# A change to a kernel

A Trainium2 kernel in raw Bass. Each change is traced through the code before it is run; then its result is given, and at the end why.

## The inputs

From the reference program:

~~~python
D_MODEL = 1024
BATCH = 1
SEQ = 512
DEPTH = 1
GRID_W = 64
CTX_LEN = 256
FF_HALF = 2816
F_GROUPS = 4
F_GROUP_DIM = 128
F_WIDTH = F_GROUPS * F_GROUP_DIM
M_HEADS = 4
M_HEAD_DIM = 256
M_WIDTH = M_HEADS * M_HEAD_DIM
CONV_K = 3
CHUNK = 128
N_ADA = 9
EPS = 1e-6
COL_F = 0
COL_Q = COL_F + F_WIDTH
COL_K = COL_Q + M_WIDTH
COL_V = COL_K + M_WIDTH
COL_O = COL_V + M_WIDTH
COL_GATES = COL_O + M_WIDTH
COL_BR = COL_GATES + 4 * M_HEADS
IN_WIDTH = COL_BR + 2 * D_MODEL
DN_HEADS = 8
DN_HEAD_DIM = 128
DN_DIM = DN_HEADS * DN_HEAD_DIM
DN_CHUNK = 64
CONV_WIDTH = 4
SGU_GROUPS = 8
SGU_GROUP_DIM = 128
SGU_DIM = SGU_GROUPS * SGU_GROUP_DIM
SGU_CHUNK = 128
N_GROUPS = 4
EXPERTS_PER_GROUP = 4
N_EXPERTS = N_GROUPS * EXPERTS_PER_GROUP
TOP_K_IN_GROUP = 2
EXPERT_FF = 256
DEEPNORM_ALPHA = (2.0 * DEPTH) ** 0.25
DEEPNORM_BETA = (8.0 * DEPTH) ** -0.25
LN_EPS = 1e-5
NORM_EPS = 1e-6
PROJ_SIZES = (3 * DN_DIM, DN_DIM, DN_HEADS, DN_HEADS, 2 * SGU_DIM, D_MODEL, D_MODEL)
def setup_inputs(seed=0):
    out = dict(first_inputs(seed))
    for name, value in second_inputs(seed + 1).items():
        if name != "x":
            out[name + "_2"] = value
    return out
def setup_inputs(seed=0):
    import zlib
    import numpy as np
    out = dict(_drawn_inputs(seed))
    spreads = {}
    factors = {'conv_b': 36.957,
     'head_g': 2.782,
     'sgu_ln_g_2': 5.486,
     'sgu_ln_b_2': 30.532,
     'router_group_b_2': 6.702,
     'router_expert_b_2': 29.398,
     'ln2_b_2': 2.851,
     'dn_norm_g_2': 2.803,
     'spatial_b_2': 2.76}
    for name, (base, spread) in spreads.items():
        noise = np.random.default_rng([zlib.crc32(name.encode()), seed]).standard_normal(out[name].shape)
        drawn = base * np.exp(spread * noise) if base else spread * noise
        out[name] = __import__('jax').numpy.asarray(drawn.astype(out[name].dtype))
    for name, factor in factors.items():
        out[name] = (out[name] * factor).astype(out[name].dtype)
    return out
~~~

## The kernel

This version passes the check below. Parts that the changes do not touch are left out, as marked.

~~~python
import numpy as np
import concourse.bass as bass
from concourse import mybir
F32 = mybir.dt.float32
F32R = mybir.dt.float32r
ALU = mybir.AluOpType
ACT = mybir.ActivationFunctionType
ds = bass.ds
P = 128
D = 1024
KT = D // P
T = 512
TC = 256
# ... lines 14 to 17 left out
MH = 4
DH = 256
NCH = T // P
NCC = TC // P
DNH = 8
NE = 16
# ... lines 24 to 26 left out
NBLK = 7
NSTAT = 4
EPG = NE // 4
NSTEP = NBLK * EPG
REC = D + 8
RING_RAW, RING_W = 6, 6
# ... lines 33 to 39 left out
TMP = CONST + 4608
MAIN = TMP + 5 * W * 4 + 1024
# ... lines 42 to 46 left out
PARAM_AT = {}
# ... lines 48 to 58 left out
START = {}
# ... lines 60 to 66 left out
class Stage:
    def __init__(self, e, name):
        self.e, self.nc, self.name, self.used = e, e.nc, name, []
    def sem(self, name):
        s = self.nc.alloc_semaphore(f"{self.name}_{name}")
        self.used.append(s)
        return s
# ... lines 74 to 83 left out
def slots(eng, a, b, body, straight=False):
    at = 0
    for name, n, _ in STREAM:
        lo, hi = max(a, at), min(b, at + n)
# ... lines 88 to 103 left out
    sp, e.loaded_upto = (e.loaded_upto, min(upto + 2, NSLOTS)), max(e.loaded_upto, min(upto + 2, NSLOTS))
# ... lines 105 to 135 left out
def pe_feature_major(e, p, kt, ntile, xh, xl, ctx, between=None, ready=None):
    done = None
    order = [(n, k) for k in range(kt) for n in range(ntile)] if ready is not None else \
        [(n, k) for n in range(ntile) for k in range(kt)]
    for n, k in order:
# ... lines 141 to 145 left out
        done = three_pass(e, e.bank[2 * p + n][:, :], e.whi[p][:, at:at + P], e.wlo[p][:, at:at + P],
                          xh[:, k, 0:T], xl[:, k, 0:T], k == 0, k == kt - 1)
    if ctx:
        for n in range(ntile):
            for k in range(kt):
                at = (n * kt + k) * P
                done = three_pass(e, e.bank[4 + p][:, n * TC:(n + 1) * TC], e.whi[p][:, at:at + P],
                                  e.wlo[p][:, at:at + P], xh[:, k, T:W], xl[:, k, T:W], k == 0, k == kt - 1)
    return done
def pe_token_major(e, p, ncol, xh, xl, ctx):
    done = None
    for t in range(NCH + (NCC if ctx else 0)):
        bank = e.bank[2 * p + t // 2] if t < NCH else e.bank[4 + p]
        out = bank[:, (t % 2) * ncol:(t % 2 + 1) * ncol]
        for k in range(KT):
            col = slice(k * ncol, (k + 1) * ncol)
            tok = slice(t * P, (t + 1) * P)
            e.nc.tensor.matmul(out, xh[:, k, tok], e.whi[p][:, col], start=k == 0, stop=False)
            e.nc.tensor.matmul(out, xh[:, k, tok], e.wlo[p][:, col], start=False, stop=False)
            done = e.nc.tensor.matmul(out, xl[:, k, tok], e.whi[p][:, col], start=False, stop=k == KT - 1)
# ... lines 166 to 174 left out
        self.e, self.st = e, Stage(e, "cond")
# ... lines 176 to 180 left out
        self.used, self.parted, self.turned, self.mixed, self.chain = (
            self.st.sem(n) for n in ("used", "parted", "turned", "mixed", "chain"))
# ... lines 183 to 201 left out
        e, V = self.e, self.e.nc.vector
# ... lines 203 to 249 left out
def prologue(e):
    st = Stage(e, "ada")
# ... lines 252 to 257 left out
    params_in, x_in, used, parted, turned, silu, ones_set, consts_set, chain = (
        st.sem(n) for n in ("params_in", "x_in", "used", "parted", "turned", "silu", "ones_set", "consts_set", "chain"))
# ... lines 260 to 323 left out
        st.sem(n) for n in ("squared", "summed", "mean_ready", "std_ready", "rstd_ready"))
# ... lines 325 to 376 left out
        self.e, self.st, self.w, self.y, self.uh, self.ul = e, Stage(e, name), w, y, uh, ul
        self.acc, self.post, self.pre, self.store = acc, post, pre, store
# ... lines 379 to 481 left out
def ffn(e, name, up, down, w, htiles, uh, ul, y, hid_at, front=None, late_load=None, cond=None):
    st = Stage(e, name)
# ... lines 484 to 493 left out
    with nc.Block() as block:
# ... lines 495 to 515 left out
        def _(pe):
            if front is not None:
                front.pe(pe)
            for half in range(2):
# ... lines 520 to 537 left out
                d0, d1 = START[f"{down}{half}"]
# ... lines 539 to 673 left out
        for st in r.stages:
            st.close()
def project_1(e, uh, ul, K, Q, V, XF, bias_tok, front, rows):
    st = Stage(e, "proj")
# ... lines 678 to 688 left out
    with nc.Block() as block:
# ... lines 690 to 702 left out
        def _(pe):
# ... lines 704 to 718 left out
            x0, x1 = START["wxf"]
# ... lines 720 to 756 left out
        def _(dve):
            front.dve(dve)
            def conv(w, conv_at, m0):
                def body(nm, i, p, g, ih, gh):
                    dve.wait_ge(e.acc_free, g + 1)
                    for n in range(2):
# ... lines 763 to 771 left out
                        for c, _ in parts_of(w):
                            lo, hi = c.start, c.stop
# ... lines 774 to 777 left out
                        for c, _ in parts_of(w):
                            lo, hi = c.start, c.stop
# ... lines 780 to 802 left out
            x0, x1 = START["wxf"]
# ... lines 804 to 818 left out
class ScanRows:
    def __init__(self, e, GR, LF, B, RM, ZERO, MP, GC, AE):
        self.e, self.st = e, Stage(e, "rows")
# ... lines 822 to 837 left out
    def link(self, dve, ins):
        self.linked += 1
        ins.then_inc(self.chain, 1)
        dve.wait_ge(self.chain, self.linked)
    def dve_gates(self, dve):
        nc, R, link = self.e.nc, 36, self.link
# ... lines 844 to 847 left out
        nc, R, link = self.e.nc, 36, self.link
# ... lines 849 to 861 left out
        nc, link, walk = self.e.nc, self.link, self.walk
# ... lines 863 to 874 left out
    def dve_rows(self, dve):
        B, RM = self.B, self.RM
        self.e.nc.vector.scalar_tensor_tensor(B[:, :], B[:, :], -1.0, RM[:, :], ALU.mult, ALU.subtract
                                              ).then_inc(self.rows_ready, 1)
# ... lines 879 to 881 left out
        for m, (rows, bank, at) in enumerate(((self.LF, 6, 0), (self.B, 6, n * R), (self.GR, 7, 0))):
# ... lines 883 to 894 left out
def scan(e, Q, K, V, C, S, HT, RM, LF, GC, AE, DEC, SEL, MASK, tnum_at):
    st = Stage(e, "scan")
# ... lines 897 to 907 left out
    W1, WM = (st.sb(n, [P, MH, P], TMP + m * 2048) for m, n in enumerate(("w1", "wm")))
# ... lines 909 to 912 left out
    sel_in, zeroed, dec_psum, dec_ready, turned, kept, bc_done, w1_done, wm_done, sw_done, kw_done, num_done, inter_done, aged, upd_done,         c_done, t_done, rd_done, h_first, h_scaled, h_again, chain = (
# ... lines 914 to 927 left out
    with nc.Block() as block:
# ... lines 929 to 934 left out
        def _(pe):
            def turn(n):
                kind, c, m = turns[n]
# ... lines 938 to 1003 left out
        def _(act):
            def keep(n):
                kind, c, m = turns[n]
# ... lines 1007 to 1082 left out
        def _(dve):
            done = [0]
            def link(ins):
                done[0] += 1
                ins.then_inc(chain, 1)
                dve.wait_ge(chain, done[0])
# ... lines 1089 to 1153 left out
class TurnGate:
    def __init__(self, e, name, x, heads, rstd, gain, gate, oh, ol, factor=None):
        self.e, self.st, self.heads, self.wide, self.factor = e, Stage(e, name), heads, D // heads, factor
# ... lines 1157 to 1161 left out
        self.chain, self.ms_ready, self.sd_ready, self.scaled, self.turned, self.v_ready, self.hi_ready, self.lo_ready = (
            self.st.sem(n) for n in ("chain", "ms_ready", "sd_ready", "scaled", "turned", "v_ready", "hi_ready",
                                     "lo_ready"))
    def dve_norm(self, dve):
        nc, done = self.e.nc, [0]
        def link(ins):
            done[0] += 1
            ins.then_inc(self.chain, 1)
            dve.wait_ge(self.chain, done[0])
# ... lines 1171 to 1180 left out
        ins = nc.vector.tensor_tensor(self.ms[:, :], self.ms[:, :], self.mv[:, :, 1], ALU.add)
        if f is not None:
            link(ins)
            link(nc.vector.tensor_tensor(self.ms[:, :], self.ms[:, :], f, ALU.mult))
            ins = nc.vector.tensor_tensor(self.ms[:, :], self.ms[:, :], f, ALU.mult)
# ... lines 1186 to 1228 left out
    st = Stage(e, "four")
# ... lines 1230 to 1235 left out
        st.sem(n) for n in ("const_in", "ab_psum", "ab_ready", "y_psum", "y_ready", "hi_ready", "lo_ready", "u_in"))
# ... lines 1237 to 1319 left out
    st = Stage(e, seg + "_s")
# ... lines 1321 to 1355 left out
    st = Stage(e, seg)
# ... lines 1357 to 1385 left out
class DeltaRows:
    def __init__(self, e, GR, R, SEL, COL, GL, at):
        self.e, self.st, self.GR, self.R, self.SEL, self.COL, self.GL = e, Stage(e, "drows"), GR, R, SEL, COL, GL
# ... lines 1389 to 1391 left out
        self.sel_in, self.x_ready, self.abs_ready, self.exp_ready, self.ln_ready, self.beta_ready, self.g_ready, \
            self.kd_pre, self.rows_ready, self.col_psum, self.col_ready, self.gl_ready, self.chain = (
                self.st.sem(n) for n in ("sel_in", "x_ready", "abs_ready", "exp_ready", "ln_ready", "beta_ready",
# ... lines 1395 to 1398 left out
    def act_rows(self, act):
        nc, e, R, x, t1, t2, H = self.e.nc, self.e, self.R, self.x, self.t1, self.t2, DNH
        db, al = PARAM_AT["dt_bias"], PARAM_AT["a_log"]
# ... lines 1402 to 1417 left out
    def dve_rows(self, dve):
        nc, R, x, t1, zero = self.e.nc, self.R, self.x, self.t1, self.zero
        done = [0]
        def link(ins):
            done[0] += 1
            ins.then_inc(self.chain, 1)
            dve.wait_ge(self.chain, done[0])
        dve.wait_ge(self.sel_in, 16)
        link(nc.vector.memset(zero[:, :], 0.0))
        dve.wait_ge(self.ln_ready, 1)
        link(nc.vector.scalar_tensor_tensor(x[:, :], x[:, :], 0.0, t1[:, :], ALU.max, ALU.add))
        link(nc.vector.tensor_scalar(x[:, :], x[:, :], self.ea[:, 0:1], -1.0, ALU.mult, ALU.mult))
        for c in range(NCH):
            cc = slice(c * P, (c + 1) * P)
            last = nc.vector.tensor_tensor_scan(R[:, 0, cc], zero[:, cc], x[:, cc], 0.0, ALU.add, ALU.add)
        last.then_inc(self.g_ready, 1)
        dve.wait_ge(self.g_ready, 1)
        for c in range(NCH):
            cc = slice(c * P, (c + 1) * P)
            last = nc.vector.tensor_scalar(x[:, cc], R[:, 0, cc], R[:, 0, (c + 1) * P - 1:(c + 1) * P], -1.0,
                                           ALU.subtract, ALU.mult)
        last.then_inc(self.kd_pre, 1)
# ... lines 1440 to 1460 left out
def project_2(e, xh, xl, QF, KF, KT_, VT, GR, RQ, CN, CK, front, rows, at):
    st = Stage(e, "proj2")
# ... lines 1463 to 1467 left out
    con_done, tap_done, silu_done, spilled, turned, kept, squared, r2_done, rr_done, chain = (
        st.sem(n) for n in ("con_done", "tap_done", "silu_done", "spilled", "turned", "kept", "squared", "r2_done",
# ... lines 1470 to 1480 left out
    with nc.Block() as block:
# ... lines 1482 to 1570 left out
        def _(dve):
            front.dve(dve)
            done = [0]
            def link(ins):
                done[0] += 1
                ins.then_inc(chain, 1)
                dve.wait_ge(chain, done[0])
# ... lines 1578 to 1593 left out
            def columns():
# ... lines 1595 to 1597 left out
                nc.vector.reciprocal(R2[:, :, :], R2[:, :, :]).then_inc(r2_done, 1)
# ... lines 1599 to 1618 left out
def delta(e, QF, KF, KT_, VT, R, SEL, COL, CN, CK, GL, LMASK, DMASK, area):
    st = Stage(e, "delta")
# ... lines 1621 to 1629 left out
    N, X, XT = ([halves(f"{n}{r}") for r in range(2)] for n in ("n", "x", "xt"))
# ... lines 1631 to 1633 left out
    EA, EB = half("ea"), half("eb")
# ... lines 1635 to 1637 left out
    s = {n: st.sem(n) for n in names}
# ... lines 1639 to 1656 left out
    with nc.Block() as block:
# ... lines 1658 to 1663 left out
        def _(pe):
# ... lines 1665 to 1685 left out
            def first_turn(c, x):
                wait(pe, "x1", 2 * c + x + 1)
# ... lines 1688 to 1787 left out
        def _(act):
            def decay(c, x):
                wait(act, "dec", 2 * c + x + 1)
                nc.scalar.activation(EA[:, :], EA[:, :], ACT.Exp)
                nc.scalar.activation(EB[:, :], EB[:, :], ACT.Exp, scale=-1.0).then_inc(s["dec_exp"], 1)
# ... lines 1793 to 1801 left out
            def turn(c, m, x):
                wait(act, "t_psum", tstep(c, m, x) + 1)
                wait(act, "xy_psum", step(c, m, x) + 1)
                nc.scalar.activation(X[c % 2][x][:, :], e.bank[x][:, :], ACT.Copy).then_inc(s["x_ready"], 1)
# ... lines 1806 to 1849 left out
        def _(pool):
# ... lines 1851 to 1858 left out
            def lowest(c, x):
# ... lines 1860 to 1862 left out
                nc.gpsimd.tensor_tensor(four(X[c % 2][x]), four(N[c % 2][x]), mask(0), ALU.mult).then_inc(s["l0"], 1)
# ... lines 1864 to 1890 left out
        def _(dve):
# ... lines 1892 to 1914 left out
            def unit(c, x):
                wait(dve, "l0", 2 * c + x + 1)
                nc.vector.scalar_tensor_tensor(four(X[c % 2][x]), four(X[c % 2][x]), -1.0,
                                               e.ident[:, :].unsqueeze(1).to_broadcast([P, 4, P]),
                                               ALU.mult, ALU.add).then_inc(s["x1"], 1)
# ... lines 1920 to 1964 left out
def sgu_project(e, xh, xl, VT, LNP, UG):
    st = Stage(e, "sguv")
# ... lines 1967 to 1969 left out
    rs = st.sb("rs", [P, NCH], TMP + 320)
    nrm = [st.sb(f"nrm{r}", [P, D], TMP + 1024 + r * D * 4) for r in range(2)]
    ln_in, gelu_done, var_ready, std_ready, chain = (st.sem(n) for n in ("ln_in", "gelu_done", "var_ready", "std_ready",
# ... lines 1973 to 1976 left out
    with nc.Block() as block:
# ... lines 1978 to 1996 left out
        def _(act):
# ... lines 1998 to 2006 left out
            nc.scalar.activation(rs[:, :], mv[:, :, 1], ACT.Sqrt, bias=e.eps[:, 1:2]).then_inc(std_ready, 1)
# ... lines 2008 to 2014 left out
        def _(dve):
            done = [0]
            def link(ins):
                done[0] += 1
                ins.then_inc(chain, 1)
                dve.wait_ge(chain, done[0])
# ... lines 2021 to 2037 left out
class Spatial:
    def __init__(self, e, VT, UG, WS, SB, gh, gl):
        self.e, self.st = e, Stage(e, "spat")
# ... lines 2041 to 2045 left out
        self.ws_in, self.w_ready, self.mixed, self.t_ready, self.v_ready, self.hi_ready, self.lo_ready = (
            self.st.sem(n) for n in ("ws_in", "w_ready", "mixed", "t_ready", "v_ready", "hi_ready", "lo_ready"))
# ... lines 2048 to 2093 left out
class OutRows:
    def __init__(self, e, yh, yl, X, XR, LN1, at):
        self.e, self.st, self.yh, self.yl, self.ready = e, Stage(e, "late"), yh, yl, None
        self.X, self.XR, self.LN1 = X, XR, LN1
        self.a, self.b = START["w_out2"]
        sb = self.st.sb
        self.hi, self.lo = (sb(n, [P, 2, T], TMP + 8192 + m * 4096, F32R) for m, n in enumerate(("xth", "xtl")))
# ... lines 2101 to 2104 left out
        self.sd, self.rs = sb("sd", [P, NCH], at + 5920), sb("rs", [P, NCH], at + 5952)
        self.MC = sb("mc", [P, NCH, 32], at + 5984)
        self.res_in, self.rw_in, self.ln_in, self.res_turned, self.res_rows, self.rwh_ready, self.rwl_ready, \
            self.gw_ready, self.const_psum, self.turned, self.hi_ready, self.lo_ready, self.routed, self.mv_ready, \
            self.sd_ready, self.chain, self.half_row, self.row_ready = (self.st.sem(n) for n in (
# ... lines 2110 to 2120 left out
    def sp_second(self, sp):
        self.ready(sp, KT - 1)
        sp.dma_start(self.LN1[:, :], self.e.dram["ln1_rows"]).then_inc(self.ln_in, 16)
# ... lines 2124 to 2144 left out
    def pe(self, pe):
        nc, e = self.e.nc, self.e
        def product(p, t, k):
            out = e.bank[2 * p + t // 2][:, (t % 2) * 256:(t % 2 + 1) * 256]
            col, tok = slice(k * 256, (k + 1) * 256), slice(t * P, (t + 1) * P)
# ... lines 2150 to 2163 left out
        def route(i):
# ... lines 2165 to 2167 left out
            for t in range(NCH):
                out, tok = e.bank[6][:, (NCH * i + t) * 32:(NCH * i + t + 1) * 32], slice(t * P, (t + 1) * P)
# ... lines 2170 to 2221 left out
    def dve_slots(self, dve):
# ... lines 2223 to 2232 left out
        for i in range(self.b - self.a):
# ... lines 2234 to 2238 left out
            for t in range(NCH):
                last = nc.vector.tensor_tensor(self.X[:, t, cols], self.X[:, t, cols],
# ... lines 2241 to 2243 left out
            for t in range(NCH):
                last = nc.vector.bn_stats(self.stats[:, t, i, :], self.X[:, t, cols])
# ... lines 2246 to 2250 left out
    def link(self, dve, ins):
        self.linked += 1
        ins.then_inc(self.chain, 1)
        dve.wait_ge(self.chain, self.linked)
    def dve_low(self, dve, i):
        if i:
            dve.wait_ge(self.routed, i)
        for n in range(2):
            dve.wait_ge(self.hi_ready, 2 * i + n + 1)
# ... lines 2260 to 2266 stand in the diff
        each = lambda x: x.unsqueeze(2).to_broadcast([P, NCH, 32])
        dve.wait_ge(self.const_psum, 1)
        link(nc.vector.tensor_copy(self.CC[:, 0, :], e.bank[7][:, 0:32]))
        link(nc.vector.tensor_tensor(self.CC[:, 1, :], e.bank[7][:, 32:64], self.RB[:, :], ALU.add))
        dve.wait_ge(self.mv_ready, 1)
# ... lines 2272 to 2293 stand in the diff
        self.tok, self.dest, self.gsel = tok, dest, gsel
        off = [TMP + 4096]
        def small(n, *dims):
            t = self.st.sb(n, [P] + list(dims), off[0])
            off[0] += (int(np.prod(dims)) * 4 + 31) // 32 * 32
            return t
        self.PRI, self.BASE0 = small("pri", 4), small("base0", 4)
        self.LG, self.EX, self.M1, self.EQ, self.MG, self.IN, self.TM, self.MA, self.MB, self.M2, self.ED, self.SM, \
            self.GP, self.W1, self.W2, self.CI = (small(n, NCH, c) for n, c in (
# ... lines 2303 to 2317 stand in the diff
        sp.dma_start(self.BASE0[:, :], d["group_base"]).then_inc(self.const_in, 16)
        sp.dma_start(self.TRI[:, :], d["before"]).then_inc(self.const_in, 16)
        sp.dma_start(self.tok[:, :, D:REC], d["rec_tail"]).then_inc(self.const_in, 16)
    def pe_count(self, pe):
        nc, e = self.e.nc, self.e
# ... lines 2323 to 2329 stand in the diff
        act.wait_ge(self.e1_pre, 1)
        nc.scalar.activation(self.EX[:, :, :], self.TM[:, :, :], ACT.Exp).then_inc(self.e1_ready, 1)
    def act_second(self, act):
        act.wait_ge(self.e2_pre, 1)
        self.e.nc.scalar.activation(self.ED[:, :, :], self.SM[:, :, :], ACT.Exp).then_inc(self.e2_ready, 1)
    def pool(self, pool, xs, scattered):
        nc = self.e.nc
        pool.wait_ge(self.dest_ready, 1)
        pool.wait_ge(self.rec_ready, 1)
        for t in range(NCH):
            pool.wait_ge(self.late.row_ready, t + 1)
            nc.gpsimd.indirect_dma_start(out=xs, out_offset=bass.IndirectOffsetOnAxis(ap=self.dest[:, t:t + 1], axis=0),
                                         in_=self.tok[:, t, :], in_offset=None).then_inc(scattered, 16)
    def dve(self, dve):
        e, nc = self.e, self.e.nc
        done = [0]
        V = nc.vector
        AX = mybir.AxisListType.X
        def link(ins):
            done[0] += 1
            ins.then_inc(self.chain, 1)
            dve.wait_ge(self.chain, done[0])
        def wide(x, n=4):
            return x.to_broadcast([P, NCH, n])
        def every(x):
            return x[:, 0, :].unsqueeze(1).to_broadcast([P, NCH, 4])
        EQ, MG, MA, MB, M1, M2, IN, TM, GP, EX, ED, SM, W1, W2, CI, LG = (
            self.EQ, self.MG, self.MA, self.MB, self.M1, self.M2, self.IN, self.TM, self.GP, self.EX, self.ED, self.SM,
            self.W1, self.W2, self.CI, self.LG)
        pri = self.PRI[:, :].unsqueeze(1).to_broadcast([P, NCH, 4])
        def first_max(out, logits, top, last_sem=None):
            link(V.tensor_tensor(EQ[:, :, :], logits, wide(top[:, :, :]), ALU.is_equal))
            link(V.tensor_tensor(EQ[:, :, :], EQ[:, :, :], pri, ALU.mult))
            link(V.tensor_reduce(M2[:, :, :], EQ[:, :, :], AX, ALU.max))
            if last_sem is None:
                link(V.tensor_tensor(out[:, :, :], EQ[:, :, :], wide(M2[:, :, :]), ALU.is_equal))
            else:
# ... lines 2367 to 2434 stand in the diff
    I32, U32 = mybir.dt.int32, mybir.dt.uint32
    tok = st.sb("tok", [P, NCH, REC], MAIN + 81920)
    XB = [st.sb(f"xb{r}", [P, REC], MAIN + 98432 + r * REC * 4) for r in range(2)]
    raw = [st.sb(f"raw{r}", [P, 2048], MAIN + 32768 + r * 8192) for r in range(RING_RAW)]
    w_at = [BASE, BASE + 16384, BASE + 32768, MAIN, MAIN + 114944, MAIN + 81920]
    wh = [st.sb(f"wh{r}", [P, 2048], w_at[r], F32R) for r in range(RING_W)]
    wl = [st.sb(f"wl{r}", [P, 2048], w_at[r] + 8192, F32R) for r in range(RING_W)]
    xsh = [st.sb(f"xsh{r}", [P, KT, P], MAIN + 16384 + r * 4096, F32R) for r in range(2)]
# ... lines 2443 to 2447 left out
    dest = st.sb("dest", [P, NCH], MAIN + 139520, U32)
    gsel = st.sb("gsel", [P, 3], MAIN + 139552, I32)
# ... lines 2450 to 2452 left out
    rs = [st.sb(f"rs{r}", [P, 1], MAIN + 139840 + r * 32) for r in range(2)]
    sd = [st.sb(f"sd{r}", [P, 1], MAIN + 139904 + r * 32) for r in range(2)]
    route = Grouping(e, late, tok, dest, gsel)
    landed = [st.sem(f"landed{r}") for r in range(RING_RAW)]
    xb_in = [st.sem(f"xb_in{r}") for r in range(2)]
    out_done = [st.sem(f"out_done{r}") for r in range(2)]
    init_done, scattered, lnp_in, hi_done, lo_done, pe_slot, silu_done, gate_done, pe_turn, hh_done, hl_done, \
        x_turn, xh_done, xs_ready, evac_done, stat_done, mv_done, sd_done, rs_done, rows_done, gain_done, y_done = (
            st.sem(n) for n in ("init_done", "scattered", "lnp_in", "hi_done", "lo_done", "pe_slot",
# ... lines 2462 to 2465 left out
    for x in range(NSTEP):
        order += [("A", x), ("B", x)] + ([("D", x - 1)] if x else [])
    order.append(("D", NSTEP - 1))
    slot = {key: s for s, key in enumerate(order)}
    def lo_ready(eng, s):
        eng.wait_ge(lo_done, s + 1)
    sp_span, pool_span = feed_ahead(e, late.b)
    with nc.Block() as block:
        @block.sync
        def _(sp):
            products_sp(e, sp, lead, (sp_span[0], late.a + 1))
            late.sp_first(sp)
            feed_sp(e, sp, (late.a + 1, sp_span[1]))
            late.sp_second(sp)
            route.sp(sp)
            sp.dma_start(e.dram["xs"], e.dram["moe_init"]).then_inc(init_done, 16)
            group = [None] * 3
            for s, (kind, x) in enumerate(order):
                b, j = x // EPG, 3 * (x % EPG) + "ABD".index(kind)
                if s == RING_RAW:
                    sp.wait_ge(scattered, 16 * NCH)
# ... lines 2487 to 2496 stand in the diff
                    sp.wait_ge(late.res_rows, 2 * NCH)
                if s == 12:
                    sp.dma_start(LNP[:, :], e.dram["ln2_rows"]).then_inc(lnp_in, 16)
                if b < NSTAT:
# ... lines 2501 to 2510 stand in the diff
        def _(pool):
            feed_pool(e, pool, pool_span)
            def deliver(b):
                r = b % 2
                pool.wait_ge(y_done, b + 1)
                pool.wait_ge(rows_done, b + 1)
                nc.gpsimd.indirect_dma_start(out=e.dram["out"], out_offset=bass.IndirectOffsetOnAxis(
                    ap=rows[r][:, :], axis=0), in_=Y[r][:, :], in_offset=None).then_inc(out_done[r], 16)
            pool.wait_ge(init_done, 16)
            route.pool(pool, e.dram["xs"], scattered)
            for b in range(NBLK):
                deliver(b)
        @block.tensor
        def _(pe):
            products_pe(e, pe, lead)
            late.pe(pe)
            route.pe_count(pe)
            def turn_block(b):
                pe.wait_ge(xb_in[b % 2], 16 * (b // 2) + 16)
# ... lines 2530 to 2559 left out
            def down(x):
# ... lines 2561 to 2563 left out
                if j == 0 and b:
                    pe.wait_ge(evac_done, b)
# ... lines 2566 to 2588 left out
        def _(act):
            products_act(e, act, lead)
            late.act(act)
            def hi(s):
                act.wait_ge(landed[s % RING_RAW], 16 * (s // RING_RAW) + 16)
                if s >= RING_W:
                    act.wait_ge(pe_slot, s - RING_W + 1)
                nc.scalar.activation(wh[s % RING_W][:, :], raw[s % RING_RAW][:, :], ACT.Copy).then_inc(hi_done, 1)
            def x_hi(b):
                act.wait_ge(x_turn, b + 1)
                if b >= 2:
                    act.wait_ge(pe_slot, slot["B", EPG * (b - 1) - 1] + 1)
                for n in range(2):
                    last = nc.scalar.activation(xsh[b % 2][:, 4 * n:4 * n + 4, :],
                                                e.bank[6 + n][:, :].rearrange("p (k t) -> p k t", t=P), ACT.Copy)
                last.then_inc(xh_done, 1)
            def silu(x):
                act.wait_ge(pe_slot, slot["B", x] + 1)
# ... lines 2607 to 2609 left out
            def hidden(x):
                act.wait_ge(pe_turn, x + 1)
                if x >= 2:
                    act.wait_ge(pe_slot, slot["D", x - 2] + 1)
# ... lines 2614 to 2618 left out
            route.act_logits(act)
            act.wait_ge(e.slot_done, late.b)
            for s in range(4):
                hi(s)
                if s == 1:
                    route.act_second(act)
            act.wait_ge(late.row_ready, NCH)
            hi(4)
            x_hi(0)
# ... lines 2628 to 2633 stand in the diff
                    hi(slot["A", x + 2])
                if x < NSTEP:
# ... lines 2636 to 2647 stand in the diff
            products_dve(e, dve, lead)
            late.dve_slots(dve)
            route.dve(dve)
            def lo(s):
                dve.wait_ge(hi_done, s + 1)
                nc.vector.tensor_tensor(wl[s % RING_W][:, :], raw[s % RING_RAW][:, :], wh[s % RING_W][:, :].bitcast(F32),
                                        ALU.subtract).then_inc(lo_done, 1)
            def x_lo(b):
                dve.wait_ge(xh_done, b + 1)
                for n in range(2):
                    last = nc.vector.tensor_tensor(xsl[b % 2][:, 4 * n:4 * n + 4, :],
                                                   e.bank[6 + n][:, :].rearrange("p (k t) -> p k t", t=P),
                                                   xsh[b % 2][:, 4 * n:4 * n + 4, :].bitcast(F32), ALU.subtract)
                last.then_inc(xs_ready, 1)
            def gate(x):
                b, j = x // EPG, x % EPG
                dve.wait_ge(silu_done, x + 1)
                dve.wait_ge(xb_in[b % 2], 16 * (b // 2) + 16)
                if x >= 2:
                    dve.wait_ge(pe_turn, x - 1)
                nc.vector.scalar_tensor_tensor(h[x % 2][:, :], sil[x % 2][:, :], XB[b % 2][:, D + j:D + j + 1],
                                               e.bank[x % 2][:, EFF:2 * EFF], ALU.mult, ALU.mult).then_inc(gate_done, 1)
            def hidden_lo(x):
                dve.wait_ge(hh_done, x + 1)
                nc.vector.tensor_tensor(hl[x % 2][:, :], e.bank[2 + x % 2][:, 0:EFF], hh[x % 2][:, :].bitcast(F32),
                                        ALU.subtract).then_inc(hl_done, 1)
            def evacuate(b):
                r = b % 2
                dve.wait_ge(pe_slot, slot["D", EPG * b + EPG - 1] + 1)
# ... lines 2677 to 2682 left out
                last.then_inc(evac_done, 1)
                nc.vector.tensor_copy(rows[r][:, :], XB[r][:, D + 4:D + 5]).then_inc(rows_done, 1)
            def normalise(b):
                r = b % 2
                dve.wait_ge(evac_done, b + 1)
# ... lines 2688 to 2692 left out
            def centre(b):
                r = b % 2
                dve.wait_ge(sd_done, b + 1)
                nc.vector.reciprocal(rs[r][:, :], sd[r][:, :]).then_inc(rs_done, 1)
                dve.wait_ge(rs_done, b + 1)
                dve.wait_ge(mv_done, b + 1)
                if b == 0:
                    dve.wait_ge(lnp_in, 16)
                nc.vector.scalar_tensor_tensor(Y[r][:, :], Y[r][:, :], mv[r][:, 0:1], LNP[:, 0:D], ALU.subtract, ALU.mult
                                               ).then_inc(gain_done, 1)
# ... lines 2703 to 2716 stand in the diff
                    gate(x)
                if x % EPG == 0 and x:
# ... lines 2719 to 2731 stand in the diff
        for stage in r.stages:
            stage.close()
    late.st.close()
    route.st.close()
    st.close()
def layout_stream(w, kt, ntile, order=None):
    k, n = w.shape
    v = w.reshape(k // P, P, n // P, P).transpose(2, 1, 0, 3)
# ... lines 2740 to 2758 left out
def layout_inputs(i):
    g = {n: np.asarray(v) for n, v in i.items()}
    dram = {}
# ... lines 2762 to 2765 left out
    xf, q, k, v, o, gt, gf, gm = np.split(w_in, np.cumsum([512, 1024, 1024, 1024, 1024, 16, 1024]), axis=1)
# ... lines 2767 to 2804 left out
        dram[n] = layout_stream(m, KT, 2)
# ... lines 2806 to 2847 left out
    tok, ch = np.kron(dft(T // 64), dft(64)), dft(P)
# ... lines 2849 to 2855 left out
    e.nc, e.dram, e.cleared = nc, dram, []
# ... lines 2857 to 2869 left out
    e.ident, e.ones, e.mean_ones = (resident(n, [P, P]) for n in ("ident", "ones", "mean_ones"))
    e.one_col, e.eps = resident("one_col", [P, 1]), resident("eps", [P, 2])
    e.bank = [nc.alloc_psum_tensor(f"bank{b}", [P, 512], F32) for b in range(8)]
# ... lines 2873 to 2876 left out
def program(nc, dram):
# ... lines 2878 to 2889 left out
    K, V, Q = at("K", [P, KT, W], 74752), at("V", [P, NCH + NCC, D + MH], 99328), at("Q", [P, KT, T], 124032)
# ... lines 2891 to 2941 left out
    back_in = [back.sem(f"in{k}") for k in range(4)]
# ... lines 2943 to 2966 left out
    X, XR, LN1 = at("X2", [P, NCH, D], 114944), at("XR2", [P, KT, T], 65536), at("LN1", [P, 2 * D], 106688)
    late = OutRows(e, yh, yl, X, XR, LN1, MAIN + 131328)
    mixed, late.ready = product_gate_split(e, "w_sgu", gh, gl, GS, GD, yh, yl,
                                           ready=lambda pe, k: pe.wait_ge(space.lo_ready, k + 1),
                                           pe_last=late.pe_first, act_last=late.act_first)
# ... lines 2972 to 2978 left out
    dram = {n[:-5]: nc.dram_tensor(n, a.shape, F32, kind="ExternalInput").ap() for n, a in arrays.items()}
    for n, shape in INTERNAL:
        dram[n] = nc.dram_tensor(f"{n}_scratch", shape, F32, kind="Internal").ap()
# ... lines 2982 to 2985 left out
~~~

## The check

Each version is built for the chip and then run in the instruction-level simulator with its race detector on. The run must end, and the outputs must be finite and agree with the reference within bounds. A version can fail by a data race, a semaphore race, a deadlock, NaN or inf, wrong values, a read of memory that it has not written, or a refusal by the build. The simulator fills memory that was never written with NaN and refuses most reads of bytes that still belong to an earlier tile.

## Change 1, to the kernel above

~~~diff
--- before.py
+++ after.py
@@ -2260,7 +2260,7 @@
             self.e.nc.vector.scalar_tensor_tensor(self.lo[:, n, :], self.e.bank[4 + n][:, :], self.gain(i, n),
                                                   self.hi[:, n, :].bitcast(F32), ALU.mult, ALU.subtract
                                                   ).then_inc(self.lo_ready, 1)
-    def dve_logits(self, dve, LG):
+    def dve_logits(self, dve, LG, tok):
         nc, e = self.e.nc, self.e
         link = lambda ins: self.link(dve, ins)
         wide = lambda m: self.CC[:, m:m + 1, :].to_broadcast([P, NCH, 32])
@@ -2272,22 +2272,24 @@
         link(nc.vector.tensor_tensor(self.MC[:, :, :], wide(0), each(self.mv[:, :, 0]), ALU.mult))
         dve.wait_ge(self.sd_ready, 1)
         link(nc.vector.reciprocal(self.rs[:, :], self.sd[:, :]))
+        self.dve_rows_first(dve, tok, (0, 1, 2))
         dve.wait_ge(self.routed, 4)
         link(nc.vector.tensor_reduce(LG[:, :, :], e.bank[6][:, :].rearrange("p (i t c) -> p t c i", i=4, c=32),
                                      mybir.AxisListType.X, ALU.add))
         link(nc.vector.tensor_tensor(LG[:, :, :], LG[:, :, :], self.MC[:, :, :], ALU.subtract))
         link(nc.vector.tensor_tensor(LG[:, :, :], LG[:, :, :], each(self.rs[:, :]), ALU.mult))
         link(nc.vector.tensor_tensor(LG[:, :, :], LG[:, :, :], wide(1), ALU.add))
-    def dve_rows(self, dve, tok, ts):
+    def dve_rows_first(self, dve, tok, ts):
         nc = self.e.nc
         dve.wait_ge(self.ln_in, 16)
         for t in ts:
             nc.vector.scalar_tensor_tensor(tok[:, t, 0:D], self.X[:, t, :], self.mv[:, t, 0:1], self.LN1[:, 0:D],
                                            ALU.subtract, ALU.mult).then_inc(self.half_row, 1)
-        for t in ts:
+    def dve_rows_second(self, dve, tok):
+        for t in range(NCH):
             dve.wait_ge(self.half_row, t + 1)
-            nc.vector.scalar_tensor_tensor(tok[:, t, 0:D], tok[:, t, 0:D], self.rs[:, t:t + 1], self.LN1[:, D:2 * D],
-                                           ALU.mult, ALU.add).then_inc(self.row_ready, 1)
+            self.e.nc.vector.scalar_tensor_tensor(tok[:, t, 0:D], tok[:, t, 0:D], self.rs[:, t:t + 1],
+                                                  self.LN1[:, D:2 * D], ALU.mult, ALU.add).then_inc(self.row_ready, 1)
 class Grouping:
     def __init__(self, e, late, tok, dest, gsel):
         self.e, self.st, self.late = e, Stage(e, "route"), late
@@ -2303,15 +2305,17 @@
                 ("lg", 32), ("ex", 4), ("m1", 1), ("eq", 4), ("mg", 4), ("in", 4), ("tm", 4), ("ma", 4), ("mb", 4),
                 ("m2", 1), ("ed", 1), ("sm", 1), ("gp", 1), ("w1", 1), ("w2", 1), ("ci", 4)))
         self.TRI = self.st.sb("tri", [P, P], MAIN + 140032)
-        self.CNT, self.PRE, self.PM, self.NT = (small(n, NCH, 4) for n in ("cnt", "pre", "pm", "nt"))
-        self.RK, self.D0, self.D1, self.LT, self.DF = (small(n, NCH, 1) for n in ("rk", "d0", "d1", "lt", "df"))
-        self.X1, self.X2, self.EE, self.EB, self.B1 = (small(n, 1, 4) for n in ("x1", "x2", "ee", "eb", "b1"))
+        self.PM, self.GT, self.IG = small("pm", NCH, 4), small("gt", NCH, 4), small("ig", NCH, 4 * EPG)
+        self.D1 = small("d1", NCH, 1)
+        self.NT, self.X1, self.X2, self.EE, self.EB, self.C0, self.DB = (
+            small(n, 1, 4) for n in ("nt", "x1", "x2", "ee", "eb", "c0", "db"))
         self.LE, self.GB = small("le", 3, 3), small("gb", 3, 1)
         assert off[0] <= TMP + 8192
         self.const_in, self.e1_pre, self.e1_ready, self.e2_pre, self.e2_ready, self.mg_ready, self.count_psum, \
-            self.dest_ready, self.rec_ready, self.chain = (
+            self.dest_ready, self.rec_ready, self.gsel_ready, self.chain = (
                 self.st.sem(n) for n in ("const_in", "e1_pre", "e1_ready", "e2_pre", "e2_ready", "mg_ready", "count_psum",
-                                         "dest_ready", "rec_ready", "chain"))
+                                         "dest_ready", "rec_ready", "gsel_ready", "chain"))
+        self.late_chain = self.st.sem("late_chain")
     def sp(self, sp):
         d = self.e.dram
         sp.dma_start(self.PRI[:, :], d["priority"]).then_inc(self.const_in, 16)
@@ -2323,7 +2327,11 @@
         pe.wait_ge(self.mg_ready, 1)
         pe.wait_ge(self.const_in, 64)
         mg = self.MG[:, :, :].rearrange("p t g -> p (t g)")
-        nc.tensor.matmul(e.bank[4][:, 0:16], self.TRI[:, :], mg, start=True, stop=True)
+        nc.tensor.matmul(e.bank[4][:, 0:16], self.TRI[:, :], mg, start=True, stop=False)
+        for t in range(NCH - 1):
+            nc.tensor.matmul(e.bank[4][:, 4 * t + 4:16], e.ones[:, :],
+                             self.MG[:, t, :].unsqueeze(1).to_broadcast([P, NCH - 1 - t, 4]),
+                             start=False, stop=t == NCH - 2)
         nc.tensor.matmul(e.bank[5][:, 0:16], e.ones[:, :], mg, start=True, stop=True).then_inc(self.count_psum, 1)
     def act_logits(self, act):
         nc = self.e.nc
@@ -2367,68 +2375,63 @@
                 V.tensor_tensor(out[:, :, :], EQ[:, :, :], wide(M2[:, :, :]), ALU.is_equal).then_inc(last_sem, 1)
                 dve.wait_ge(last_sem, 1)
         dve.wait_ge(self.const_in, 64)
-        self.late.dve_logits(dve, LG)
+        V.tensor_scalar(self.C0[:, 0, :], self.BASE0[:, :], -1.0, 384.0, ALU.mult, ALU.add)
+        V.memset(self.EB[:, :, :], 0.0)
+        self.late.dve_logits(dve, LG, self.tok)
         lg = LG[:, :, 0:4]
         link(V.tensor_reduce(M1[:, :, :], lg, AX, ALU.max))
         V.tensor_tensor(TM[:, :, :], lg, wide(M1[:, :, :]), ALU.subtract).then_inc(self.e1_pre, 1)
         first_max(MG, lg, M1, self.mg_ready)
-        self.late.dve_rows(dve, self.tok, (0, 1))
-        dve.wait_ge(self.e1_ready, 1)
-        link(V.tensor_reduce(GP[:, :, :], EX[:, :, :], AX, ALU.add))
-        for n in range(4):
-            sub = LG[:, :, 4 + EPG * n:4 + EPG * (n + 1)]
-            link(V.tensor_tensor(TM[:, :, :] if n else IN[:, :, :], sub, wide(MG[:, :, n:n + 1]), ALU.mult))
-            if n:
-                link(V.tensor_tensor(IN[:, :, :], IN[:, :, :], TM[:, :, :], ALU.add))
+        ig = self.IG[:, :, :].rearrange("p t (g x) -> p t g x", g=4)
+        link(V.tensor_tensor(ig, LG[:, :, 4:4 + 4 * EPG].rearrange("p t (g x) -> p t g x", g=4),
+                             MG[:, :, :].unsqueeze(3).to_broadcast([P, NCH, 4, EPG]), ALU.mult))
+        link(V.tensor_reduce(IN[:, :, :], self.IG[:, :, :].rearrange("p t (g x) -> p t x g", g=4), AX, ALU.add))
         link(V.tensor_reduce(M1[:, :, :], IN[:, :, :], AX, ALU.max))
         first_max(MA, IN[:, :, :], M1)
         link(V.scalar_tensor_tensor(IN[:, :, :], MA[:, :, :], -BIG, IN[:, :, :], ALU.mult, ALU.add))
         link(V.tensor_reduce(W2[:, :, :], IN[:, :, :], AX, ALU.max))
+        V.tensor_tensor(SM[:, :, :], W2[:, :, :], M1[:, :, :], ALU.subtract).then_inc(self.e2_pre, 1)
         first_max(MB, IN[:, :, :], W2)
-        V.tensor_tensor(SM[:, :, :], W2[:, :, :], M1[:, :, :], ALU.subtract).then_inc(self.e2_pre, 1)
-        self.late.dve_rows(dve, self.tok, (2, 3))
+        self.late.dve_rows_first(dve, self.tok, (3,))
         dve.wait_ge(self.count_psum, 1)
         rank = e.bank[4][:, 0:16].rearrange("p (t g) -> p t g", g=4)
-        link(V.tensor_copy(self.CNT[:, :, :], e.bank[5][:, 0:16].rearrange("p (t g) -> p t g", g=4)))
-        V.memset(self.PRE[:, 0, :], 0.0)
-        link(V.tensor_copy(self.PRE[:, 1, :], self.CNT[:, 0, :]))
-        for t in range(2, NCH):
-            link(V.tensor_tensor(self.PRE[:, t, :], self.PRE[:, t - 1, :], self.CNT[:, t - 1, :], ALU.add))
-        V.tensor_tensor(self.NT[:, 0, :], self.PRE[:, NCH - 1, :], self.CNT[:, NCH - 1, :], ALU.add)
-        link(V.tensor_tensor(self.PM[:, :, :], rank, self.PRE[:, :, :], ALU.add))
+        counts = e.bank[5][:, 0:16].rearrange("p (t g) -> p g t", g=4)
+        link(V.tensor_reduce(self.NT[:, 0, :], counts, AX, ALU.add))
+        link(V.tensor_scalar(self.X1[:, :, :], self.NT[:, :, :], 128.5, None, ALU.is_gt))
+        link(V.scalar_tensor_tensor(self.X2[:, :, :], self.NT[:, :, :], 256.5, self.X1[:, :, :], ALU.is_gt, ALU.add))
+        link(V.scalar_tensor_tensor(self.X1[:, :, :], self.NT[:, :, :], 384.5, self.X2[:, :, :], ALU.is_gt, ALU.add))
+        link(V.tensor_copy(self.EB[:, 0, 1:4], self.X1[:, 0, 0:3]))
+        link(V.tensor_tensor(self.EE[:, 0, 2:4], self.EB[:, 0, 2:4], self.X1[:, 0, 0:2], ALU.add))
+        V.tensor_copy(self.EB[:, 0, 2:3], self.EE[:, 0, 2:3])
+        link(V.tensor_tensor(self.EB[:, 0, 3:4], self.EE[:, 0, 3:4], self.X1[:, 0, 0:1], ALU.add))
+        link(V.scalar_tensor_tensor(self.DB[:, :, :], self.EB[:, :, :], 128.0, self.C0[:, :, :], ALU.mult, ALU.add))
+        V.tensor_tensor(self.PM[:, :, :], rank, self.BASE0[:, :].unsqueeze(1).to_broadcast([P, NCH, 4]), ALU.add)
+        link(V.scalar_tensor_tensor(self.GT[:, :, :], rank, 127.5, every(self.DB), ALU.is_gt, ALU.mult))
+        link(V.tensor_tensor(self.PM[:, :, :], self.PM[:, :, :], self.GT[:, :, :], ALU.add))
         link(V.tensor_tensor(self.PM[:, :, :], self.PM[:, :, :], MG[:, :, :], ALU.mult))
-        V.tensor_reduce(self.RK[:, :, :], self.PM[:, :, :], AX, ALU.add)
-        link(V.tensor_scalar(self.X1[:, :, :], self.NT[:, 0:1, :], 128.5, None, ALU.is_gt))
-        link(V.scalar_tensor_tensor(self.X2[:, :, :], self.NT[:, 0:1, :], 256.5, self.X1[:, :, :], ALU.is_gt, ALU.add))
-        link(V.scalar_tensor_tensor(self.X1[:, :, :], self.NT[:, 0:1, :], 384.5, self.X2[:, :, :], ALU.is_gt, ALU.add))
-        link(V.tensor_copy(self.EE[:, 0, 0:1], self.X1[:, 0, 0:1]))
-        for g in range(1, 4):
-            link(V.tensor_tensor(self.EE[:, 0, g:g + 1], self.EE[:, 0, g - 1:g], self.X1[:, 0, g:g + 1], ALU.add))
-        link(V.tensor_tensor(self.EB[:, :, :], self.EE[:, :, :], self.X1[:, :, :], ALU.subtract))
+        link(V.tensor_reduce(self.D1[:, :, :], self.PM[:, :, :], AX, ALU.add))
+        V.tensor_copy(self.dest[:, :], self.D1[:, :, 0]).then_inc(self.dest_ready, 1)
+        dve.wait_ge(self.e1_ready, 1)
+        link(V.tensor_reduce(GP[:, :, :], EX[:, :, :], AX, ALU.add))
+        dve.wait_ge(self.e2_ready, 1)
+        link(V.scalar_tensor_tensor(W1[:, :, :], ED[:, :, :], 1.0, GP[:, :, :], ALU.add, ALU.mult))
+        link(V.reciprocal(W1[:, :, :], W1[:, :, :]))
+        link(V.tensor_tensor(TM[:, :, :], MB[:, :, :], wide(ED[:, :, :]), ALU.mult))
+        link(V.tensor_tensor(CI[:, :, :], MA[:, :, :], TM[:, :, :], ALU.add))
+        V.tensor_tensor(self.tok[:, :, D:D + 4], CI[:, :, :], wide(W1[:, :, :]), ALU.mult).then_inc(self.rec_ready, 1)
+        self.late.dve_rows_second(dve, self.tok)
+    def dve_groups(self, dve):
+        V, done = self.e.nc.vector, [0]
+        def link(ins):
+            done[0] += 1
+            ins.then_inc(self.late_chain, 1)
+            dve.wait_ge(self.late_chain, done[0])
+        link(V.tensor_tensor(self.EE[:, :, :], self.EB[:, :, :], self.X1[:, :, :], ALU.add))
         for b in range(3):
             last = V.tensor_scalar(self.LE[:, b, :], self.EE[:, 0, 0:3], b + 0.5, None, ALU.is_lt)
         link(last)
-        link(V.tensor_reduce(self.GB[:, :, :], self.LE[:, :, :], AX, ALU.add))
-        V.tensor_copy(self.gsel[:, :], self.GB[:, :, 0])
-        link(V.tensor_scalar(self.B1[:, :, :], self.EB[:, :, :], 128.0, 384.0, ALU.mult, ALU.add))
-        link(V.tensor_tensor(self.PM[:, :, :], MG[:, :, :], every(self.B1), ALU.mult))
-        link(V.tensor_reduce(self.D1[:, :, :], self.PM[:, :, :], AX, ALU.add))
-        link(V.tensor_tensor(self.PM[:, :, :], MG[:, :, :], self.BASE0[:, :].unsqueeze(1).to_broadcast([P, NCH, 4]),
-                             ALU.mult))
-        link(V.tensor_reduce(self.D0[:, :, :], self.PM[:, :, :], AX, ALU.add))
-        V.tensor_scalar(self.LT[:, :, :], self.RK[:, :, :], 127.5, None, ALU.is_lt)
-        link(V.tensor_tensor(self.DF[:, :, :], self.D0[:, :, :], self.D1[:, :, :], ALU.subtract))
-        link(V.tensor_tensor(self.DF[:, :, :], self.DF[:, :, :], self.LT[:, :, :], ALU.mult))
-        link(V.tensor_tensor(self.D1[:, :, :], self.D1[:, :, :], self.RK[:, :, :], ALU.add))
-        link(V.tensor_tensor(self.D1[:, :, :], self.D1[:, :, :], self.DF[:, :, :], ALU.add))
-        V.tensor_copy(self.dest[:, :], self.D1[:, :, 0]).then_inc(self.dest_ready, 1)
-        dve.wait_ge(self.e2_ready, 1)
-        link(V.scalar_tensor_tensor(W1[:, :, :], ED[:, :, :], 1.0, GP[:, :, :], ALU.add, ALU.mult))
-        link(V.reciprocal(W1[:, :, :], W1[:, :, :]))
-        link(V.tensor_tensor(W2[:, :, :], W1[:, :, :], ED[:, :, :], ALU.mult))
-        link(V.tensor_tensor(CI[:, :, :], MA[:, :, :], wide(W1[:, :, :]), ALU.mult))
-        link(V.tensor_tensor(TM[:, :, :], MB[:, :, :], wide(W2[:, :, :]), ALU.mult))
-        V.tensor_tensor(self.tok[:, :, D:D + 4], CI[:, :, :], TM[:, :, :], ALU.add).then_inc(self.rec_ready, 1)
+        link(V.tensor_reduce(self.GB[:, :, :], self.LE[:, :, :], mybir.AxisListType.X, ALU.add))
+        V.tensor_copy(self.gsel[:, :], self.GB[:, :, 0]).then_inc(self.gsel_ready, 1)
 def moe(e, lead, late):
     nc = e.nc
     st = Stage(e, "moe")
@@ -2487,10 +2490,6 @@
                     sp.dma_start(XB[0][:, :], e.dram["xs"][0:P, :]).then_inc(xb_in[0], 16)
                 if s == RING_RAW + 2:
                     sp.dma_start(XB[1][:, :], e.dram["xs"][P:2 * P, :]).then_inc(xb_in[1], 16)
-                if kind == "A" and x % EPG == 0 and b >= 2:
-                    sp.wait_ge(evac_done, b - 1)
-                    sp.wait_ge(rows_done, b - 1)
-                    sp.dma_start(XB[b % 2][:, :], e.dram["xs"][b * P:(b + 1) * P, :]).then_inc(xb_in[b % 2], 16)
                 if s >= RING_RAW:
                     lo_ready(sp, s - RING_RAW)
                 elif s == 4:
@@ -2501,10 +2500,15 @@
                     src = e.dram["moe_w"][b * 3 * EPG + j]
                 else:
                     if group[b - NSTAT] is None:
-                        sp.wait_ge(route.dest_ready, 1)
+                        sp.wait_ge(route.gsel_ready, 1)
                         group[b - NSTAT] = sp.value_load(gsel[0:1, b - NSTAT:b - NSTAT + 1], min_val=0, max_val=3)
                     src = e.dram["moe_w"][ds(group[b - NSTAT] * (3 * EPG) + j, 1)].rearrange("a p n -> p (a n)")
                 sp.dma_start(raw[s % RING_RAW][:, :], src).then_inc(landed[s % RING_RAW], 16)
+                if kind == "D" and x % EPG == EPG - 1 and 2 <= b + 1 < NBLK:
+                    sp.wait_ge(evac_done, b)
+                    sp.wait_ge(rows_done, b)
+                    sp.dma_start(XB[(b + 1) % 2][:, :], e.dram["xs"][(b + 1) * P:(b + 2) * P, :]
+                                 ).then_inc(xb_in[(b + 1) % 2], 16)
             for r in range(2):
                 sp.wait_ge(out_done[r], 16 * ((NBLK + 1 - r) // 2))
         @block.gpsimd
@@ -2628,6 +2632,8 @@
             act.wait_ge(scattered, 16 * NCH)
             hi(5)
             for x in range(NSTEP + 1):
+                if x % EPG == EPG - 1 and x // EPG + 1 < NBLK:
+                    x_hi(x // EPG + 1)
                 if x:
                     hidden(x - 1)
                 if 0 < x < NSTEP - 2:
@@ -2636,12 +2642,10 @@
                     silu(x)
                 if x + 2 < NSTEP:
                     hi(slot["B", x + 2])
+                if x + 1 < NSTEP:
+                    hi(slot["D", x + 1])
                 if x % EPG == 1 and x > EPG:
                     root(x // EPG - 1)
-                if x % EPG == EPG - 1 and x // EPG + 1 < NBLK:
-                    x_hi(x // EPG + 1)
-                if x + 1 < NSTEP:
-                    hi(slot["D", x + 1])
             root(NBLK - 1)
         @block.vector
         def _(dve):
@@ -2703,14 +2707,20 @@
                 dve.wait_ge(gain_done, b + 1)
                 nc.vector.scalar_tensor_tensor(Y[r][:, :], Y[r][:, :], rs[r][:, :], LNP[:, D:2 * D], ALU.mult, ALU.add
                                                ).then_inc(y_done, 1)
-            for n in range(4):
+            route.dve_groups(dve)
+            dve.wait_ge(scattered, 16 * NCH)
+            for n in range(3):
                 lo(n)
             x_lo(0)
-            for n in range(4, RING_W):
+            for n in range(3, RING_W):
                 lo(n)
             for x in range(NSTEP + 1):
+                if x % EPG == EPG - 1 and x // EPG + 1 < NBLK:
+                    x_lo(x // EPG + 1)
                 if x:
                     hidden_lo(x - 1)
+                if 0 < x < NSTEP:
+                    lo(slot["D", x])
                 if 0 < x < NSTEP - 2:
                     lo(slot["A", x + 2])
                 if x < NSTEP:
@@ -2719,13 +2729,9 @@
                     evacuate(x // EPG - 1)
                 if x + 2 < NSTEP:
                     lo(slot["B", x + 2])
-                if x % EPG == EPG - 1 and x // EPG + 1 < NBLK:
-                    x_lo(x // EPG + 1)
-                if x + 1 < NSTEP:
-                    lo(slot["D", x + 1])
                 if x % EPG == 0 and x:
                     normalise(x // EPG - 1)
-                if x % EPG == 1 and x > EPG:
+                if x % EPG == 2 and x > EPG:
                     centre(x // EPG - 1)
             centre(NBLK - 1)
     for r in lead:
~~~

### Trace

1. Hunks in order.
   - `dve_logits` takes `tok` and calls `dve_rows_first` for tiles 0-2 before `routed` 4.
   - `dve_rows` splits into `dve_rows_first` and `dve_rows_second` (`half_row`, `row_ready`).
   - `Grouping` drops CNT, PRE, RK, D0, LT, DF and B1; adds GT, IG, C0, DB and the semaphores `gsel_ready`, `late_chain`.
   - `pe_count` adds three matmuls into bank 4.
   - `Grouping.dve` is rewritten; `dve_groups` holds the gsel part.
   - In `moe`: SP loads XB later and waits `gsel_ready`; ACT moves `x_hi` to the head of step x; DVE adds a `scattered` wait and moves `x_lo`, `lo(D)` and `centre`.

2. Early rows. `dve_rows_first(dve, tok, (0, 1, 2))` reads X, `mv` and LN1. `mv_ready` has been waited on, and the method waits `ln_in` 16. Can SP be stuck before the LN1 load? `late.sp_second(sp)` precedes `route.sp(sp)`, and DVE already waits `const_in` 64 before `dve_logits`, so SP is past it. `half_row` runs 1,2,3 and then 4 from `(3,)`. `dve_rows_second` waits t+1 for t=0..3, and `rs` was linked. tok spans MAIN+81920 to 98432, while LN1 (106688) and X2 (114944) lie above. `rec_tail` was already landing in those rows. The remaining lines of `late.pe` that run beside this write are left out.

3. Space for small tiles. LG 512, eight 4-wide 512, seven 1-wide 224, PRI and BASE0 64, PM and GT 128, IG 256, D1 32, seven of 32 make 224, LE and GB 96. The sum is 2048, so `off[0]` ends at TMP+6144, under the assert at TMP+8192.

4. Rank matmuls. TRI×mg starts bank 4 columns 0:16. The trips t=0,1,2 write columns 4:16, 8:16, 12:16 with rhs `[P,3,4]`, `[P,2,4]`, `[P,1,4]`: 12, 8 and 4 elements, matching. Does `start=False` add? The Trainium skill's PSUM page says a matmul without the first flag accumulates where the written bit is set, and the first matmul set all 16 columns. Tile 3 receives the counts of tiles 0+1+2, which is the old PRE. Bank 5's start is another bank. `count_psum` sits on the last matmul, and matmuls complete in program order by the TensorE page. Operands are F32 in SBUF with a zero step on the free side only.

5. Destination arithmetic. With X1 = [a,b,c,d], EB becomes [0,a,b,c]. EE[2:4] is [a+b, b+c], EB[2] becomes a+b and EB[3] becomes a+b+c: the exclusive prefix. DB is 128·EB + 384 − BASE0. PM is rank + BASE0 + (rank>127.5)·DB, so rank 127 gives BASE0+127 and rank 128 gives 128·EB+512, equal to the old D1+RK. MG masks other groups. `every(self.DB)` has DB as `[P,1,4]`, which fits its `x[:, 0, :]`. Each stt takes at most one PSUM input. The unlinked EB[2] copy and PM add are each followed on the same queue by a linked operation before they are read.

6. Who first writes the new names? C0 follows the `const_in` wait. EB's memset precedes its column 0 reads. NT is written before X1, and IG before its reduce. `ig` has three free dims, t, g, x; LG[4:20] merges to fewer and MG repeats along x, so the 3-D layout holds it.

7. Scratch reuse. ACT reads TM for `EX`; the old loop wrote TM after `e1_ready`. The new first rewrite of TM is `MB*ED`, also after `e1_ready`. SM goes to ACT early, and `first_max(MB,...)` writes EQ, M2 and MB only. (ED+1)·GP inverted, then (MA+MB·ED)·W1, is the same weight as before.

8. `dve_groups`. EE = EB+X1 is the inclusive prefix as before, and gsel is released through `gsel_ready`, which SP now waits on at b=4. `late_chain` is fresh, so its count from 1 cannot meet the other chain's increments.

9. The `scattered` wait before `lo(0)`: can it hang? Pool needs `dest_ready`, `rec_ready` and `row_ready`, all incremented earlier on DVE, and `init_done` from SP before its slots. SP needs no `lo` until s=6. ACT runs `hi(0)`..`hi(4)` without it. After scatter SP loads XB[0], so `x_lo(0)` can proceed after `lo(2)`. That closes.

10. Order of `lo`. Slots: A0=0, B0=1, A1=2, B1=3, D0=4, A2=5, B2=6, D1=7, A3=8, B3=9, D2=10. DVE issues 0..5; x=0 gives 6; x=1 gives 7, 8, 9; x=2 gives 10, 11, 12. At x=25: D25, A27, B27; then D26 at 26 and D27 at 27. Increasing throughout, so `lo_done` ≥ s+1 still means slot s. ACT's `hi` order is unchanged.

11. Does later `lo(D)` starve the ring? At ACT x=2, `hi(13)` needs slot 13 loaded, so `lo(7)`, issued by DVE at x=1 just after `hidden_lo(0)`, whose input ACT gave at x=1. No circle.

12. XB load. At D7 (slot 25) SP needs `lo(19)`=D5, done at DVE x=5, then `evac_done` 1. Block 2 goes to XB[0], whose old block 0 was evacuated. `x_hi(2)` comes at ACT x=7, later. b=1..5 load blocks 2..6; block 6 follows D23. The count `xb_in` 16·(b//2)+16 is kept.

13. `x_hi(b+1)` now precedes `hidden(x-1)` at x=4b+3. Question: does PE transpose block b+1 before it needs `hidden(x-1)`, that is before `down(x-1)`? If it transposes after the up products of x or after h(x-1) is turned, all its inputs come from steps already issued. If after `down(x-1)`, ACT and PE would wait for each other. The PE loop is left out, so no failure follows from printed lines. `xsh` reuse keeps its `pe_slot` wait, and `x_lo` follows `xh_done`.

14. `centre(b)` at x=4b+6 follows `root(b)` at 4b+5 and precedes `evacuate(b+1)` at its block end; x=26 gives `centre(5)`, and `centre(6)` ends the list. Rings of two in `rs`, `sd` and `Y` hold.

15. Weighing: values agree, counters stay ordered, and the new buffers are written before they are read. The riskiest new access is the early tok write, closed by `mv_ready`, `ln_in` and the prior use of the region by `rec_tail`; the riskiest order is `x_hi` before `hidden`, which rests on the unseen PE order. The forecast is a pass, with deadlock as the main alternative.

Verdict before the run: it passes the check (chance of passing: 72 in 100).

### Result

The version passed the check. It also gave the right result on a Trainium2 chip.

## Why change 1 passed

A near version failed with a semaphore race:

~~~text
SemaphoreRace: DVE (I-20014) waits for semaphore $220 moe_scattered >= 48, which can be met by Pool (I-16747) (incremented it to 16), Pool (I-16751) (incremented it to 32), Pool (I-16755) (incremented it to 48) and also by Pool (I-16751) (incremented it to 32), Pool (I-16755) (incremented it to 48), Pool (I-16759) (incremented it to 64): on hardware the wait may pass after either.
~~~

From that version to this one:

~~~diff
--- before.py
+++ after.py
@@ -2708,5 +2708,6 @@
                 nc.vector.scalar_tensor_tensor(Y[r][:, :], Y[r][:, :], rs[r][:, :], LNP[:, D:2 * D], ALU.mult, ALU.add
                                                ).then_inc(y_done, 1)
-            dve.wait_ge(scattered, 16 * (NCH - 1))
+            route.dve_groups(dve)
+            dve.wait_ge(scattered, 16 * NCH)
             for n in range(3):
                 lo(n)
~~~

It could most easily break at the new DVE line `dve.wait_ge(scattered, 16 * NCH)`. `pool` issues `NCH` = 4 scatters, each ending in `.then_inc(scattered, 16)`, so the total is 64. Only all four together reach 64, so the wait has one meaning. The same value is used by ACT before `hi(5)`, whose `wh` lies over `tok` at `MAIN + 81920`, and by SP at `s == RING_RAW`.

The near version had `16 * (NCH - 1)`, which is 48. Its message lists two sets that meet it: I-16747, I-16751, I-16755, or I-16751, I-16755, I-16759. The deciding rule comes from the message and agrees with the DMA skill page: a shared queue does not order a later DMA's writes after an earlier DMA's writes, and an intermediate semaphore value does not say which bytes have landed.

The same hunk adds `route.dve_groups(dve)`, which raises `gsel_ready` that SP waits on at the first dynamic block. Without it the printed lines show no increment of that semaphore, so SP would likely hang. The near version lacks the call too, but the message shown for its run reports only the race, so the hang is inferred. The call reads the `EB` and `X1` that `Grouping.dve` left. The waits inside it count a fresh `late_chain`.

The trace in hindsight. The forecast was right. Step 9 came nearest, but asked only whether the `scattered` wait hangs; it never counted 4 × 16 = 64 or asked which scatters meet it. Step 8 covers the added call.

Step 15 is false in saying the early tok write is closed by "the prior use of the region by `rec_tail`": that DMA writes columns `D:REC`, 8 of 1032, while the early rows write `0:D`. Step 2 leaned on the same point and on left-out `late.pe` lines.

The sums in steps 3, 5, 10, 12 and 14 recount correctly. Step 13 rested on the left-out PE loop; the pass settles that no deadlock arose there, and that the early tok write raced with nothing the checker saw.

To carry over. When a wait is added on a semaphore that several DMAs raise, check that its value is the full sum of the increments issued, leaving out only those ordered after the wait or after the increments it counts, so that no other subset can meet it. When work moves into a new method, check that the call which raises its semaphore is there.
